# A change to a kernel

A Trainium2 kernel in raw Bass. Each change is traced through the code before it is run; then its result is given, and at the end why.

## The inputs

From the reference program:

~~~python
D_MODEL = 1024
BATCH = 1
SEQ = 256
DEPTH = 1
RET_HEADS = 8
RET_DK = 64
RET_DV = 128
DN_HEADS = 8
DN_DK = 128
DN_DV = 128
CHUNK = 128
SHORT_CONV = 4
FFN_CONV = 3
D_FF = 2816
ROPE_BASE = 10000.0
EPS = 1e-6
GN_EPS = 1e-5
RET_QK = RET_HEADS * RET_DK
RET_V = RET_HEADS * RET_DV
DN_QK = DN_HEADS * DN_DK
DN_V = DN_HEADS * DN_DV
SPLITS = (RET_QK, RET_QK, RET_V, RET_V, DN_QK, DN_QK, DN_V, DN_V, DN_HEADS, DN_HEADS, D_MODEL, D_MODEL)
D_IN = sum(SPLITS)
DN_CONV_CH = 2 * DN_QK + DN_V
DEPTH_2 = 2
N_META = 16
N_MIXERS = 2
EXPAND = 2
D_INNER = EXPAND * D_MODEL
RMS_EPS = 1e-6
N_RWKV_LAYERS = (DEPTH_2 + 1) // 2
N_MLA_LAYERS = DEPTH_2 // 2
RWKV_HEAD = 64
RWKV_HEADS = D_INNER // RWKV_HEAD
DECAY_LORA = 64
AAA_LORA = 64
RWKV_WIDTHS = (D_INNER, D_INNER, D_INNER, D_INNER, DECAY_LORA, AAA_LORA)
N_LERP = len(RWKV_WIDTHS)
RWKV_IN = sum(RWKV_WIDTHS)
GN_EPS_2 = 64e-5
MLA_HEADS = 16
QK_NOPE = 128
QK_ROPE = 64
V_HEAD = 128
Q_LORA = 512
KV_LORA = 256
Q_BLOCK = 128
def setup_inputs(seed=0):
    out = dict(first_inputs(seed))
    for name, value in second_inputs(seed + 1).items():
        if name != "x":
            out[name + "_2"] = value
    return out
def setup_inputs(seed=0):
    import zlib
    import numpy as np
    out = dict(_drawn_inputs(seed))
    spreads = {}
    factors = {'ffn_conv_b': 3.617,
     'rwkv_k_k_2': 3.21,
     'rwkv_ln_w_2': 2.977,
     'mla_q_norm_2': 5.043,
     'mla_kv_norm_2': 3.786,
     'rwkv_ln_b_2': 3.705}
    for name, (base, spread) in spreads.items():
        noise = np.random.default_rng([zlib.crc32(name.encode()), seed]).standard_normal(out[name].shape)
        drawn = base * np.exp(spread * noise) if base else spread * noise
        out[name] = __import__('jax').numpy.asarray(drawn.astype(out[name].dtype))
    for name, factor in factors.items():
        out[name] = (out[name] * factor).astype(out[name].dtype)
    return out
~~~

## The kernel

This version passes the check below. Parts that the changes do not touch are left out, as marked.

~~~python
from contextlib import ExitStack
import numpy as np
import concourse.bass as bass
from concourse import mybir
F32 = mybir.dt.float32
F32R = mybir.dt.float32r
ALU = mybir.AluOpType
ACT = mybir.ActivationFunctionType
AX_X = mybir.AxisListType.X
P = 128
D = 1024
DT = D // P
T1 = 256
META = 16
T2 = T1 + META
H1 = 8
CH = 128
DFF = 2816
FT = DFF // P
# ... lines 20 to 22 left out
RCH = [(0, META), (META, CH), (META + CH, CH)]
INNER = 2048
IT = INNER // P
AH = 16
LEVELS = 7
EPS = 1e-6
GN_EPS = 1e-5
# ... lines 30 to 35 stand in the diff
UP_EARLY = 4
FFN_END = 2064 + (FT + DT) * T1
W_HI_RW, XG_LO = 15888, 25904
CB = 16
UB = 8
# ... lines 41 to 49 left out
MLA_CKV, MLA_ROPE, MLA_G = 512, 768, 832
def weight_order():
    def tile(w, k, m, off=0):
        return (w, k * P, [(off + m * P, P)])
    def outs(w, off, ms, kt):
        return [tile(w, k, m, off) for m in ms for k in range(kt)]
    def wide(w, k, off):
        return [(w, k * P, [(off + j * P, P)]) for j in range(4)]
    order = []
# ... lines 59 to 79 left out
    for m, k0, k1 in OUT_PIECES:
        order += [tile("rwkv_w_out_2", k, t) for k in range(k0, k1) for t in m]
    order += outs("mla_w_in_2", MLA_CKV, range(2), DT)
    order += [("mla_w_in_2", k * P, [(MLA_ROPE, 64), (MLA_ROPE, 64)]) for k in range(DT)]
    order += outs("mla_w_in_2", 0, range(4), DT)
# ... lines 85 to 96 stand in the diff
RW_OUTS = (8, 1, 1, 8, 1, 8, 1)
RW_AHEAD = 8 + 1 + 1 + 8 + 1 + 7
# ... lines 99 to 102 left out
OUT_PIECES = [((0,), 0, 14), ((1,), 0, 14), ((2,), 0, 14), ((3,), 0, 14), ((4,), 0, 14), (range(5), 14, 15)]
OUT_ENDS = [2, 0, 1, 3, 4]
OUT_PIECES += [((t,), 15, 16) for t in OUT_ENDS] + [((t,), 0, 16) for t in (5, 6, 7)]
OUT_PARTS = len(OUT_PIECES) - 8
# ... lines 107 to 139 left out
    return sum(RET_FILL[x] for x in names[:names.index(slot) + 1])
NBLOCKS = len(weight_order())
NCHUNKS = -(-NBLOCKS // CB)
def ring_slots():
# ... lines 144 to 147 left out
    last = [max((d for d in range(c) if slots[d] == s), default=None) for c, s in enumerate(slots)]
    return slots, times, last
SLOT, TIMES, REPLACES = ring_slots()
# ... lines 151 to 160 left out
def constants():
# ... lines 162 to 190 left out
    lane = np.arange(P) % 64
    ang = (np.arange(T2, dtype=f)[None, :] * inv[lane % 32][:, None]).astype(f).astype(np.float64)
# ... lines 193 to 205 stand in the diff
    same = (i // 64) == (j // 64)
    large = [same & ((i % 64) >> l == (j % 64) >> l) for l in range(1, LEVELS)]
    i = np.arange(META)[None, :]
    small = [(i // 8 == j // 8) & ((i % 8) >> l == (j % 8) >> l) for l in range(1, 4)]
    return np.concatenate(large, axis=1) * 1.0, np.concatenate(small, axis=1) * 1.0
# ... lines 211 to 222 left out
def build(nc, xT, metaT, wstream, vecs, consts, decays, wdbda, wlora, outT):
    ctx = ExitStack()
    with ctx:
# ... lines 226 to 228 left out
        def S(name):
            if name not in sems:
                sems[name] = ctx.enter_context(nc.semaphore(name))
            return sems[name]
# ... lines 233 to 238 left out
        sd = sb("sd", [P, T2])
        rs = sb("rs", [P, T2])
# ... lines 241 to 243 left out
        def part(name, shape, dtype=F32R):
            return over_arena.enter_context(nc.sbuf_tensor(name, shape, dtype))
# ... lines 246 to 253 left out
        with ExitStack() as over_arena:
            part("arena_start", [P, FFN_END], F32)
            w_hi2, w_lo2 = part("w_hi2", [P, HALVES, UB * P]), part("w_lo2", [P, HALVES, UB * P])
            u_hi, u_lo = part("u_hi", [P, DT, T1]), part("u_lo", [P, DT, T1])
            prod_hi, prod_lo = part("prod_hi", [P, FT, T1]), part("prod_lo", [P, FT, T1])
# ... lines 259 to 267 stand in the diff
            part("up_to_w_hi", [P, W_HI_RW - 7 * DT * T2], F32)
            w_hi_rw = part("w_hi_rw", [P, HALVES, UB * P])
            part("up_to_xg_lo", [P, XG_LO - W_HI_RW - HALVES * UB * P], F32)
            xg_lo = part("xg_lo", [P, DT, T2])
            part("up_to_ring", [P, ARENA - XG_LO - DT * T2], F32)
            ring_lo = part("ring_lo", [P, SLOTS * CB * P])
        taken = [0]
        def area(at, *dims, of=None):
            n = int(np.prod(dims))
            assert at + n <= ARENA, (at, n)
            v = (arena if of is None else of)[:, at:at + n]
            if len(dims) == 2:
                v = v.rearrange("p (a b) -> p a b", a=dims[0])
            elif len(dims) == 3:
                v = v.rearrange("p (a b c) -> p a b c", a=dims[0], b=dims[1])
            elif len(dims) == 4:
                v = v.rearrange("p (a b c d) -> p a b c d", a=dims[0], b=dims[1], c=dims[2])
            taken[0] = at + n
            return v
        raw = area(0, 24, T1 + 3)
# ... lines 288 to 361 left out
        sqf = sq[:, :, :].rearrange("p a b -> p (a b)")
# ... lines 363 to 387 left out
        ckv = area(taken[0], 2, T2)
        cqn = area(taken[0], 4, T2)
# ... lines 390 to 405 stand in the diff
            return con[0:rows_, COFF[name]:COFF[name] + n]
        def V(name, t, rows_=P):
            return vec[0:rows_, VOFF[name] + t:VOFF[name] + t + 1]
# ... lines 409 to 423 left out
        def over(ap, n):
            r, c = ap.shape
            return ap.unsqueeze(1).to_broadcast([r, n, c])
# ... lines 427 to 440 left out
        rw_block = ffn_block + (UP_EARLY + ffn_units) * UB
        unit_start += [rw_block + i * UB for i in range(GATES_WHOLE, GATES_FIRST)]
# ... lines 443 to 449 stand in the diff
        def head_units(block):
            return min(rw_end + (block - head_block) // UB + HALVES, len(unit_start))
        def down_units(b):
            return min(up_units + 3 + FT * (b + 1) // UB, ffn_end)
# ... lines 454 to 465 left out
        def unit(i):
            at = ring_at(unit_start[i])
# ... lines 468 to 470 left out
            hi, lo = (w_hi1, w_lo1) if i < first_units else (w_hi2, w_lo2) if i < ffn_end else (w_hi3, w_lo3)
            return whole, hi[:, i % HALVES, :], lo[:, i % HALVES, :], unit_start[i] // CB
        def split_lo(engine, ops, i, signal):
            whole, hi, lo, c = unit(i)
            wait_loaded(engine, c)
            engine.wait_ge(S("w_hi_ready"), i + 1)
            ops.tensor_tensor(lo, whole, hi.bitcast(F32), ALU.subtract).then_inc(S(signal), 1)
        @block.sync
        def _(sp):
# ... lines 480 to 483 left out
            for c in range(NCHUNKS):
                last = REPLACES[c]
                if c == HALF_RING[1]:
                    sp.wait_ge(S("rw_pair_done"), PAIRS)
                if last is not None and last * CB in unit_at and not ffn_end <= unit_at[last * CB] < rw_end:
                    sp.wait_ge(S("w_lo_even"), unit_at[last * CB] // 2 + 1)
                    sp.wait_ge(S("w_lo_odd"), unit_at[last * CB] // 2 + 1)
                elif last is not None:
                    sp.wait_ge(S("proj_done"), last_reader[last])
# ... lines 493 to 505 left out
            for half in range(2):
                sp.wait_ge(S("h_tile"), 32 + 4 * (half + 1))
# ... lines 508 to 510 left out
        def _(pe):
            blk = [0]
            pn = [0]
            seen = [-1]
            def weights(width=1):
# ... lines 516 to 520 left out
                at = ring_at(b)
                blk[0] += width
                return ring[:, at:at + width * P]
            def free_bank():
                if pn[0] >= 2:
                    pe.wait_ge(S("proj_taken"), pn[0] - 1)
# ... lines 527 to 536 left out
            def project_split(x_hi, x_lo, kt, signal=None, base=0, T=T1):
                b = free_bank()
                for k in range(kt):
                    j = (blk[0] - unit_start[0]) % UB
                    i = unit_at[blk[0] - j]
                    if j == 0:
                        pe.wait_ge(S(("w_lo_even", "w_lo_odd")[i % 2]), i // 2 + 1)
                    blk[0] += 1
                    if signal is not None:
                        pe.wait_ge(S(signal), base + k + 1)
                    hi, lo = [x[:, j * P:(j + 1) * P] for x in unit(i)[1:3]]
                    nc.tensor.matmul(b[:, 0:T], hi, x_hi[:, k, :], start=k == 0, stop=False)
                    nc.tensor.matmul(b[:, 0:T], hi, x_lo[:, k, :], start=False, stop=False)
                    ins = nc.tensor.matmul(b[:, 0:T], lo, x_hi[:, k, :], start=False, stop=k == kt - 1)
                    if j == UB - 1 and k != kt - 1:
                        ins.then_inc(S("unit_used"), 1)
                ins.then_inc(S("proj_done"), 1)
            def project_tokens(lhs, kt, spans):
                b0 = blk[0]
                for t, (a, n) in enumerate(spans):
                    blk[0] = b0
                    b = free_bank()
                    for k in range(kt):
                        ins = nc.tensor.matmul(b[0:n, :], lhs(k)[:, a:a + n], weights(4), start=k == 0, stop=k == kt - 1)
                    ins.then_inc(S("proj_done"), 1)
# ... lines 562 to 571 left out
            def project_and_sum(rhs, kt, T, signal=None):
                for m in range(DT + 2):
                    if m < DT:
                        project(rhs, kt, T, None if m else signal)
                    if m >= 2:
                        sum_tile(m - 2, DT, T)
# ... lines 578 to 587 left out
                ins = nc.tensor.matmul(bank[3 + b // 2][:, (b % 2) * T1:(b % 2 + 1) * T1], C("perm"), qkraw[:, b, :],
                                       start=True, stop=True)
# ... lines 590 to 648 left out
                ins = nc.tensor.matmul(bank[3][:, 8 * j:8 * j + 8], rows[0:8, r, c * CH:(c + 1) * CH], C("ident", 8, 8),
                                       start=True, stop=True)
# ... lines 651 to 687 left out
                    nc.tensor.transpose(bank[6][:, m * P:(m + 1) * P], conv[:, 16 + hd, t], C("ident"))
                for m, hd, t in dn_tiles(g):
                    ins = nc.tensor.transpose(bank[7][:, m * P:(m + 1) * P], conv[:, hd, t], C("ident"))
# ... lines 691 to 699 left out
                    ins = nc.tensor.transpose(bank[2][:, m * P:(m + 1) * P], ATd[:, m, :], C("ident"))
# ... lines 701 to 866 left out
            def grams(p, c):
                t0, n = RCH[c]
                t = slice(t0, t0 + n)
                banks = ((5, 6), (2, 3), (4, 7))[c]
                at = 256 if c == 0 else 0
# ... lines 872 to 877 left out
            def turned_grams(p):
                for c in (1, 2, 0):
                    t0, n = RCH[c]
                    at = (320, 0, P)[c]
# ... lines 882 to 886 left out
            def to_tokens(p, c, b):
                t0, n = RCH[c]
                for j, src in enumerate((gin[:, p % 2, 4, :], bk[:, 1, :], bk[:, 0, :])):
                    ins = nc.tensor.transpose(bank[b][0:n, j * P:(j + 1) * P], src[:, t0:t0 + n], C("ident"))
# ... lines 891 to 895 left out
            def chain_z(p, c):
                t0, n = RCH[c]
# ... lines 898 to 917 left out
            def chain_y(p, c):
                t0, n = RCH[c]
# ... lines 920 to 977 left out
                        ins = nc.tensor.transpose(bank[3][:, 2 * P:3 * P], U0w[:, l % 2, 0:P], C("ident"))
# ... lines 979 to 1025 left out
            pe.wait_ge(S("proj_taken"), pn[0] + 1)
# ... lines 1027 to 1038 left out
            for m in range(2 + 1):
                project(u2, DT, T2, None if m else "u_tile", 2 * DT)
            norm(2, T2)
            for _m in range(4):
                project(u2, DT, T2)
# ... lines 1044 to 1087 stand in the diff
                pe.wait_ge(S("at_pT_taken"), hd + 1)
# ... lines 1089 to 1118 stand in the diff
            taken_n = [0]
            parts_done = [0]
            chain = [0]
            def link(ins):
                chain[0] += 1
                ins.then_inc(S("act_chain"), 1)
                act.wait_ge(S("act_chain"), chain[0])
            def take(out, func=ACT.Copy, rows_=slice(0, P), n=T1, **kw):
                i = taken_n[0]
                taken_n[0] += 1
                act.wait_ge(S("proj_done"), i + 1 + parts_done[0])
                nc.scalar.activation(out, bank[i % 2][rows_, 0:n], func, **kw).then_inc(S("proj_taken"), 1)
            norm_n = [0]
            def norm_square(src, slot, T):
                nc.scalar.activation(sq[:, slot, 0:T], src, ACT.Square).then_inc(S("norm_sq"), 1)
            def norm_root(T, width):
                norm_n[0] += 1
                act.wait_ge(S("norm_sum"), norm_n[0])
                nc.scalar.activation(sd[:, 0:T], bank[2][:, 0:T], ACT.Sqrt, bias=eps_col(0), scale=1.0 / width)\
                    .then_inc(S("norm_sd"), 1)
            def norm_of_h(base, T):
                for t in range(DT):
                    if base is not None:
                        act.wait_ge(S("h_tile"), base + t + 1)
# ... lines 1143 to 1145 left out
            def split_hi(upto):
                while split[0] < min(upto, len(unit_start)):
                    i = split[0]
                    split[0] += 1
                    whole, hi, _, c = unit(i)
# ... lines 1151 to 1153 left out
                    nc.scalar.activation(hi, whole, ACT.Copy).then_inc(S("w_hi_ready"), 1)
            def root_table():
                nc.scalar.activation(eps_col(3), eps_col(0), ACT.Sqrt)
            def take_for_sum(outs, base):
                root_table()
                for b in range(DT + 1):
# ... lines 1160 to 1163 left out
                    if b >= 1:
                        act.wait_ge(S("h_tile"), base + b)
                        norm_square(h[:, b - 1, META:], b - 1, T1)
                        nc.scalar.activation(hg[:, b - 1, :], h[:, b - 1, META:], ACT.Copy, scale=V("g_ffn", b - 1))\
# ... lines 1168 to 1181 stand in the diff
            act.wait_ge(S("x_loaded"), 16)
            act.wait_ge(S("con_first"), 16)
            norm_of_h(None, T1)
            def round_u(ts):
                for t in ts:
                    act.wait_ge(S("u_tile"), t + 1)
# ... lines 1188 to 1204 left out
            def take_conv(b):
# ... lines 1206 to 1210 left out
                nc.scalar.activation(conv[:, b, :], bank[i % 2][:, 0:T1], ACT.Copy, scale=w).then_inc(S("proj_taken"), 1)
# ... lines 1212 to 1221 left out
            for b in range(8):
# ... lines 1223 to 1229 left out
                elif b == 3:
# ... lines 1231 to 1233 left out
                    nc.scalar.activation(sd[0:8, 0:1], V("a_log", 0, 8), ACT.Exp).then_inc(S("row_ln"), 1)
# ... lines 1235 to 1242 left out
            for hd in range(H1):
# ... lines 1244 to 1246 left out
                if hd == 2:
                    act.wait_ge(S("proj_taken"), 44)
# ... lines 1249 to 1253 left out
            nc.scalar.activation(rows[0:8, 4, :], rows[0:8, 2, :], ACT.Exp).then_inc(S("rows_exp"), 1)
            for g in range(4):
# ... lines 1256 to 1261 left out
                nc.scalar.activation((rn2, rn2b)[g % 2], bank[2 + 4 * (g % 2)][:, :], ACT.Sqrt, bias=eps_col(1)).then_inc(S("ret_sd"), 1)
# ... lines 1263 to 1266 left out
            for n in range(8):
# ... lines 1268 to 1275 left out
                nc.scalar.activation((rn2, rn2b)[n % 2], bank[3][:, :], ACT.Sqrt, bias=eps_col(0)).then_inc(S("l2_sd"), 1)
# ... lines 1277 to 1279 left out
                else:
                    act.wait_ge(S("proj_taken"), taken_n[0])
# ... lines 1282 to 1292 left out
            def dn_tokens(g):
                act.wait_ge(S("dn_grams"), g + 1)
                for i in range(2):
# ... lines 1296 to 1300 left out
                    ins = nc.scalar.activation(kbg[:, i, :], bank[7][:, (2 * i + 1) * P:(2 * i + 2) * P], ACT.Copy,
                                               scale=cols[:, 40 + hd:41 + hd])
# ... lines 1303 to 1356 left out
                        act.wait_ge(S("u_tile"), DT + t + 1)
# ... lines 1358 to 1361 left out
            def take_up(m, j):
# ... lines 1363 to 1367 left out
                nc.scalar.activation(upc[:, s, :], bank[i % 2][:, 0:T1], ACT.Identity, scale=V("ffn_conv_w", 2 * 44 + j * FT + m),
                                     bias=V("ffn_conv_b", j * FT + m)).then_inc(S("proj_taken"), 1)
# ... lines 1370 to 1397 left out
                act.wait_ge(S("h_tile"), DT + b + 1)
# ... lines 1399 to 1406 left out
            def scale(dst, row, t):
# ... lines 1408 to 1504 left out
            def deviation(p):
# ... lines 1506 to 1508 left out
                nc.scalar.activation(sdn, bank[6][:, 0:T2], ACT.Sqrt, bias=eps_col(2)).then_inc(S("rw_sd"), 1)
# ... lines 1510 to 1525 left out
            act.wait_ge(S("rw_zeroed"), 3)
# ... lines 1527 to 1605 left out
            for b in range(2):
                take_and_square(ckv[:, b, :], b)
            take(kr[:, 0, :], n=T2)
            norm_root(T2, 256)
# ... lines 1610 to 1616 stand in the diff
                    norm_root(T2, 512)
                    split_hi(rw_end + 1)
# ... lines 1619 to 1677 stand in the diff
            V_ = nc.vector
            def link(ins):
                chain[0] += 1
                ins.then_inc(S("dve_chain"), 1)
                dve.wait_ge(S("dve_chain"), chain[0])
# ... lines 1683 to 1693 left out
            V_.memset(raw[:, :, 0:3], 0.0).then_inc(S("raw_zeroed"), 1)
            dve.wait_ge(S("x_loaded"), 16)
            dve.wait_ge(S("vec_loaded"), 16)
            for t in range(DT):
                V_.tensor_scalar(xm[:, t, :], h[:, t, META:], V("g_mix", t), None, ALU.mult).then_inc(S("hg_ready"), 1)
# ... lines 1699 to 1701 left out
            def split_even(upto):
                while 2 * evens[0] < min(upto, len(unit_start)):
                    split_lo(dve, V_, 2 * evens[0], "w_lo_even")
                    evens[0] += 1
# ... lines 1706 to 1710 left out
            for t in range(DT):
                dve.wait_ge(S("u_tile"), t + 1)
# ... lines 1713 to 1717 left out
            cosb, sinb = C("cos", T1), C("sin", T1)
# ... lines 1719 to 1727 left out
            V_.tensor_tensor(qk, qk, qkraw, ALU.add).then_inc(S("qk_ready"), 1)
# ... lines 1729 to 1745 left out
            for s, first in enumerate(CONV_FROM):
                ahead = 4 + 8 * (s + 1) + 2
                split_even(ahead)
                dve.wait_ge(S("proj_taken"), 12 + 8 * (s + 1))
                for n, tap in enumerate((0, 1, 2)):
                    split_even(min(ahead + 2 * n + 2, first_units))
                    for b in range(8):
                        w = V("dn_conv_w", tap * 24 + first + b)
                        src, dst = raw[:, 8 * s + b, tap:tap + T1], conv[:, 8 * s + b, :]
# ... lines 1755 to 1827 left out
                link(V_.tensor_tensor(Ea, ATd, over(C("pair"), 4), ALU.mult))
                V_.tensor_tensor(first_halves(Upd[1]), by_bit1(Ea), by_bit1(over(C("ident"), 4)), ALU.add).then_inc(S("dn_step"), 1)
# ... lines 1830 to 1868 left out
                V_.tensor_tensor(gd[:, b, :], gd[:, b, :], bank[b % 2][:, 0:T1], ALU.mult).then_inc(S("proj_taken"), 1)
# ... lines 1870 to 1876 left out
                    V_.tensor_tensor(h[:, b, META:], h[:, b, META:], outs[:, b, :], ALU.add).then_inc(S("h_tile"), 1)
# ... lines 1878 to 1891 left out
                    dve.wait_ge(S("h_tile"), DT)
# ... lines 1893 to 1903 left out
                dve.wait_ge(S("u_tile"), DT + t + 1)
# ... lines 1905 to 1909 left out
            for m in range(FT + 1):
# ... lines 1911 to 1919 left out
                if m < FT:
# ... lines 1921 to 1929 left out
                    for tap in range(2):
                        for j in range(2):
                            w = V("ffn_conv_w", tap * 44 + j * FT + m)
                            src, dst = up[:, s + j, tap:tap + T1], upc[:, s + j, :]
# ... lines 1934 to 1972 left out
                                        op0=ALU.mult, op1=ALU.mult).then_inc(S("h_tile"), 1)
# ... lines 1974 to 2088 left out
            for p in range(PAIRS):
# ... lines 2090 to 2107 left out
                        V_.tensor_tensor(first_halves(Up[1]), by_bit1(GG[:, p % 2, :, 0:P]), by_bit1(over(C("ident"), 4)), ALU.add)
# ... lines 2109 to 2114 left out
                dve.wait_ge(S("proj_taken"), p0 + rw_at(p, R_BONUS) + 1)
# ... lines 2116 to 2171 left out
                chain_state(PAIRS - 1, c)
            scale_norm(PAIRS - 1)
# ... lines 2174 to 2188 stand in the diff
            dve.wait_ge(S("h_tile"), 4 * DT)
            norm([u[:, t, :] for t in range(DT)], [h[:, t, :] for t in range(DT)],
                 [V("norm_pre_2", 8 + t) for t in range(DT)], T2, "u_tile")
            norm([ckvn[:, t, :] for t in range(2)], [ckv[:, t, :] for t in range(2)],
                 [V("mla_kv_norm_2", t) for t in range(2)], T2, "lat_ready")
            cosb, sinb = C("cos", T2), C("sin", T2)
            dve.wait_ge(S("kr_swapped"), 1)
            link(V_.tensor_tensor(kr[:, 1, :], kr[:, 0, :], cosb, ALU.mult))
            link(V_.tensor_tensor(kr[:, 0, :], bank[3][:, 0:T2], sinb, ALU.mult))
            V_.tensor_tensor(kr[:, 1, :], kr[:, 1, :], kr[:, 0, :], ALU.add).then_inc(S("kr_ready"), 1)
            norm([cqn[:, t, :] for t in range(4)], [cq[:, t, :] for t in range(4)],
# ... lines 2200 to 2257 stand in the diff
        def _(pool):
            for i in range(1, first_units, 2):
                split_lo(pool, nc.gpsimd, i, "w_lo_odd")
            pool.wait_ge(S("ret_decayed"), 8)
            nc.gpsimd.memset(U0w, 0.0).then_inc(S("rw_zeroed"), 1)
            pool.wait_ge(S("rw_zeroed"), 1)
            nc.gpsimd.memset(A20p, 0.0).then_inc(S("rw_zeroed"), 1)
            pool.wait_ge(S("rw_zeroed"), 2)
            nc.gpsimd.memset(T0, 0.0).then_inc(S("rw_zeroed"), 1)
            pool.wait_ge(S("rw_zeroed"), 3)
            pool.wait_ge(S("proj_done"), 92 + 2 * FT + DT)
            nc.gpsimd.memset(lo[64:128, 0, :], 0.0).then_inc(S("lo_zeroed"), 1)
            pool.wait_ge(S("lo_zeroed"), 1)
# ... lines 2271 to 2276 stand in the diff
def gemm_sizes():
    n = [DT] * 8 + [0, 4 * DT] * 2 + [DT] * 56 + [DT] * 8 + [14, 2] + [DT] * 14 + [DT] * (2 * FT) + [FT] * 8
    n += [2 * DT - 1, 1] + [DT] * (PAIRS - 1)
# ... lines 2280 to 2287 stand in the diff
    from concourse.bass_utils import run_bass_kernel_spmd as _run
    a = {k: np.asarray(v) for k, v in inputs.items()}
    two = {k: (v[0] if v.ndim == 3 else v) for k, v in a.items()}
    stream = np.zeros((NCHUNKS, P, CB, P), np.float32)
    for b, (w, r0, pieces) in enumerate(weight_order()):
        at = 0
# ... lines 2294 to 2323 left out
~~~

## The check

Each version is built for the chip and then run in the instruction-level simulator with its race detector on. The run must end, and the outputs must be finite and agree with the reference within bounds. A version can fail by a data race, a semaphore race, a deadlock, NaN or inf, wrong values, a read of memory that it has not written, or a refusal by the build. The simulator fills memory that was never written with NaN and refuses most reads of bytes that still belong to an earlier tile.

## Change 1, to the kernel above

~~~diff
--- before.py
+++ after.py
@@ -30,6 +30,7 @@
 GN_EPS_2 = 64e-5
 DECAY_C = float(np.exp(-0.5))
 SCALE_A = float(192 ** -0.5)
+SCORES = META + CH + T2
 ARENA = 31872
 AT_QK, AT_SCORES, AT_COLS = 14408, 20552, 26104
 MLA_END = 16240
@@ -85,12 +86,18 @@
     for g in range(4):
         for k in range(2):
             order += [("mla_w_kv_up_2", k * P, [((4 * g + j) * 256 + 128, P)]) for j in range(4)]
-    for h in range(AH):
-        if h % 2 == 0:
-            order += [("mla_w_q_up_2", k * P, [(h * 192 + 128, 64), (h * 192 + 320, 64)]) for k in range(4)]
-        order += [("mla_w_q_up_2", k * P, [(h * 192, P)]) for k in range(4)]
-        order += [("mla_w_kv_up_2", k * P, [(h * 256, P)]) for k in range(2)]
+    def queries_keys(h):
+        r = [("mla_w_q_up_2", k * P, [(h * 192 + 128, 64), (h * 192 + 320, 64)]) for k in range(4)]
+        for i in (h, h + 1):
+            r += [("mla_w_q_up_2", k * P, [(i * 192, P)]) for k in range(4)]
+            r += [("mla_w_kv_up_2", k * P, [(i * 256, P)]) for k in range(2)]
+        return r
+    order += queries_keys(0)
+    for h in range(0, AH, 2):
         order += outs("mla_w_in_2", MLA_G, [h], DT)
+        if h + 2 < AH:
+            order += queries_keys(h + 2)
+        order += outs("mla_w_in_2", MLA_G, [h + 1], DT)
     order += outs("mla_w_out_2", 0, range(8), IT)
     return order
 R_K, R_W, R_A, R_R, R_KK, R_V, R_BONUS = range(7)
@@ -193,13 +200,10 @@
     sign = np.where(lane < 32, -1.0, 1.0)[:, None]
     out["cos"], out["sin"] = np.cos(ang), np.sin(ang) * sign
     neg = -3.0e38
-    m = np.zeros((P, 384))
-    m[:, 0:128] = np.where(j >= i, 0, neg)
-    m[:, 256:384] = m[:, 0:128]
+    m = np.zeros((P, SCORES))
+    m[:, META:META + P] = np.where(j >= i, 0, neg)
+    m[:, SCORES - P:] = m[:, META:META + P]
     out["amask"] = m
-    m = np.zeros((P, T2))
-    m[:META, 256:] = np.where(j >= i, 0, neg)[:META, :META]
-    out["amask2"] = m
     return out
 def pair_masks():
     i, j = np.arange(P)[None, :], np.arange(P)[:, None]
@@ -259,9 +263,9 @@
         with ExitStack() as over_arena:
             part("arena_start2", [P, MLA_END], F32)
             w_hi3, w_lo3 = part("w_hi3", [P, HALVES, UB * P]), part("w_lo3", [P, HALVES, UB * P])
-            cqn_hi, cqn_lo = part("cqn_hi", [P, 4, T2]), part("cqn_lo", [P, 4, T2])
+            cqn_hi, cqn_lo = part("cqn_hi", [P, 4, T1]), part("cqn_lo", [P, 4, T1])
             ckvn_hi, ckvn_lo = part("ckvn_hi", [P, 2, T2]), part("ckvn_lo", [P, 2, T2])
-            u2_hi, u2_lo = part("u2_hi", [P, DT, T2]), part("u2_lo", [P, DT, T2])
+            u2_hi, u2_lo = part("u2_hi", [P, DT, T1]), part("u2_lo", [P, DT, T1])
         with ExitStack() as over_arena:
             x_lo, x_hi = part("x_lo", [P, 3, DT, T2]), part("x_hi", [P, 3, DT, T2])
             xg_hi = part("xg_hi", [P, DT, T2])
@@ -390,16 +394,15 @@
         ckvn = area(taken[0], 2, T2)
         kr = area(taken[0], 2, T2)
         vt = area(taken[0], 3, INNER)
-        om = area(taken[0], AH, T2)
-        qr = area(taken[0], 2, 3, T2)
-        nm = area(taken[0], 2, 12)
-        atanh = area(taken[0], T2)
+        om = area(taken[0], AH, T1)
+        qr = area(taken[0], 2, 3, T1)
+        nm = area(taken[0], 2, 8)
+        atanh = area(taken[0], T1)
         assert taken[0] <= MLA_END
         hin = uf[:, 0:6 * T2].rearrange("p (a b c) -> p a b c", a=2, b=3)
-        pr = sqf[:, 0:768].rearrange("p (a b) -> p a b", a=2)
-        pr2 = sqf[:, 768:768 + 2 * T2].rearrange("p (a b) -> p a b", a=2)
-        pT = sqf[:, 768 + 2 * T2:768 + 2 * T2 + 864].rearrange("p (a b) -> p a b", a=2)
-        mo2 = area(3808, DT, T2)
+        pr = sqf[:, 0:2 * SCORES].rearrange("p (a b) -> p a b", a=2)
+        pT = sqf[:, 2 * SCORES:2 * SCORES + 1280].rearrange("p (a b) -> p a b", a=2)
+        mo2 = area(3808, DT, T1)
         mo = area(3 * DT * T2, DT, T2)
         bank = [ctx.enter_context(nc.psum_tensor(f"bank{i}", [P, 512], F32)) for i in range(8)]
         def C(name, n=P, rows_=P):
@@ -443,7 +446,7 @@
         unit_start += [rw_block + (i + 1) * UB for i in range(GATES_FIRST, PAIRS + 3 * PAIRS)]
         rw_pairs, rw_end = ffn_end + PAIRS - GATES_WHOLE, len(unit_start)
         assert rw_block % CB == 0 and HALF_RING[0] * CB > rw_block and rw_end % 2 == 0
-        head_block = NBLOCKS - 8 * IT - sum([4 * (hd % 2 == 0) + 4 + 2 + DT for hd in range(AH)])
+        head_block = NBLOCKS - 8 * IT - 4 * UB * (AH // 2)
         unit_start += list(range(head_block, NBLOCKS - 8 * IT, UB))
         assert head_block % CB == 0 and ffn_end % 2 == 0
         unit_at = {b: i for i, b in enumerate(unit_start)}
@@ -1044,44 +1047,49 @@
             nc.tensor.matmul(bank[3][:, 0:T2], C("perm"), kr[:, 0, :], start=True, stop=True).then_inc(S("kr_swapped"), 1)
             pe.wait_ge(S("lat_ready"), 2)
             for g in range(4):
-                project_tokens(lambda k: ckvn[:, k, :], 2, [(0, P), (P, P), (2 * P, META)])
+                project_tokens(lambda k: ckvn[:, k, :], 2, RCH)
                 if g == 0:
                     norm(4, T2, 2)
             in_ready = {}
-            def project_q(hd):
-                if hd % 2 == 0:
-                    project_split(cqn_hi, cqn_lo, 4, T=T2)
-                    raw = pn[0]
-                project_split(cqn_hi, cqn_lo, 4, T=T2)
-                if hd % 2 == 0:
-                    pe.wait_ge(S("proj_taken"), raw)
-                    nc.tensor.matmul(bank[2][:, 0:T2], C("perm"), qr[:, (hd // 2) % 2, 0, :], start=True, stop=True)\
-                        .then_inc(S("qr_swapped"), 1)
-            def project_k(hd):
+            q_hi, q_lo = cqn_hi, cqn_lo
+            def project_rope_q(pair):
+                project_split(q_hi, q_lo, 4)
+                raw = pn[0]
+                project_split(q_hi, q_lo, 4)
+                return raw
+            def swap_q(pair, raw):
+                pe.wait_ge(S("proj_taken"), raw)
+                nc.tensor.matmul(bank[2][:, 0:T1], C("perm"), qr[:, pair % 2, 0, :], start=True, stop=True)\
+                    .then_inc(S("qr_swapped"), 1)
+            def project_k_q_k(pair):
                 project_split(ckvn_hi, ckvn_lo, 2, T=T2)
-                in_ready[hd] = pn[0]
-            def scores(hd):
-                q, k = hin[:, hd % 2, 0, :], hin[:, hd % 2, 1, :]
-                r = slice(64 * (hd % 2), 64 * (hd % 2) + 64)
-                qrot, krot = qr[r, (hd // 2) % 2, 2, :], kr[r, 1, :]
-                pe.wait_ge(S("proj_taken"), in_ready[hd])
-                pe.wait_ge(S("qr_ready"), hd // 2 + 1)
-                if hd >= 1:
-                    pe.wait_ge(S("at_masked"), hd)
-                for o, q0, nq, nk in ((bank[3][:, 0:128], 0, P, 128), (bank[3][:, 128:384], P, P, 256), (bank[4][0:META, 0:T2], 2 * P, META, T2)):
-                    nc.tensor.matmul(o, q[:, q0:q0 + nq], k[:, 0:nk], start=True, stop=False)
-                    ins = nc.tensor.matmul(o, qrot[:, q0:q0 + nq], krot[:, 0:nk], start=False, stop=True)
-                ins.then_inc(S("at_scores"), 1)
+                project_split(q_hi, q_lo, 4)
+                project_split(ckvn_hi, ckvn_lo, 2, T=T2)
+                in_ready[pair] = pn[0]
+            def project_gate():
+                project_split(u2_hi, u2_lo, DT)
+            def scores(pair):
+                pe.wait_ge(S("proj_taken"), in_ready[pair])
+                pe.wait_ge(S("qr_ready"), pair + 1)
+                if pair >= 1:
+                    pe.wait_ge(S("at_masked"), 2 * pair)
+                for at, q0, nk in ((0, 0, META + CH), (META + CH, P, T2)):
+                    for j in range(2):
+                        nc.tensor.matmul(bank[3 + j][:, at:at + nk], hin[:, j, 0, q0:q0 + P], hin[:, j, 1, 0:nk], start=True, stop=False)
+                    for j in range(2):
+                        r = slice(64 * j, 64 * j + 64)
+                        ins = nc.tensor.matmul(bank[3 + j][:, at:at + nk], qr[r, pair % 2, 2, q0:q0 + P], kr[r, 1, 0:nk],
+                                               start=False, stop=True)
+                        if q0:
+                            ins.then_inc(S("at_scores"), 1)
             def transpose_probs(hd):
-                pb = hd % 2
+                p = pr[:, hd % 2, :]
                 pe.wait_ge(S("at_probs"), hd + 1)
                 if hd >= 1:
                     pe.wait_ge(S("at_pT_taken"), hd)
-                for o, src, n in ((bank[6][:, 0:128], pr[:, pb, 0:128], P), (bank[6][:, 128:256], pr[:, pb, 128:256], P),
-                                  (bank[6][:, 256:272], pr2[0:META, pb, 0:128], META),
-                                  (bank[6][:, 272:400], pr[:, pb, 256:384], P), (bank[6][:, 400:416], pr2[0:META, pb, 128:256], META),
-                                  (bank[6][0:META, 416:432], pr2[0:META, pb, 256:272], META)):
-                    ins = nc.tensor.transpose(o, src, C("ident", n, n))
+                for o, at in ((bank[6][:, 0:P], META), (bank[6][:, P:2 * P], 2 * META + CH), (bank[6][:, 2 * P:3 * P], SCORES - P),
+                              (bank[5][:, 0:P], 0), (bank[5][:, P:2 * P], META + CH)):
+                    ins = nc.tensor.transpose(o, p[:, at:at + P], C("ident"))
                 ins.then_inc(S("at_pT"), 1)
             def values(hd):
                 pb = hd % 2
@@ -1089,30 +1097,37 @@
                 if hd >= 1:
                     pe.wait_ge(S("at_o_taken"), hd)
                 v = slice(hd * P, (hd + 1) * P)
-                nc.tensor.matmul(bank[7][:, 0:T2], vt[:, 0, v], pT[:, pb, 0:T2], start=True, stop=False)
-                nc.tensor.matmul(bank[7][:, P:T2], vt[:, 1, v], pT[:, pb, 272:416], start=False, stop=False)
-                nc.tensor.matmul(bank[7][:, 2 * P:T2], vt[0:META, 2, v], pT[0:META, pb, 416:432], start=False, stop=True)\
+                nc.tensor.matmul(bank[7][:, 0:T1], vt[:, 1, v], pT[:, pb, 0:T1], start=True, stop=False)
+                nc.tensor.matmul(bank[7][:, P:T1], vt[:, 2, v], pT[:, pb, T1:3 * P], start=False, stop=False)
+                nc.tensor.matmul(bank[7][:, 0:T1], vt[:, 0, v], pT[:, pb, 3 * P:], start=False, stop=True)\
                     .then_inc(S("at_o"), 1)
-            pe.wait_ge(S("mla_lo"), 2 + DT + 4)
-            project_q(0)
-            project_k(0)
-            project_split(u2_hi, u2_lo, DT, T=T2)
+            pe.wait_ge(S("mla_lo"), 2 + 4)
+            raw = project_rope_q(0)
+            project_k_q_k(0)
+            swap_q(0, raw)
             pe.wait_ge(S("kr_ready"), 1)
-            for hd in range(AH):
-                scores(hd)
-                if hd >= 1:
-                    transpose_probs(hd - 1)
-                if hd + 1 < AH:
-                    project_q(hd + 1)
-                if hd >= 1:
-                    values(hd - 1)
-                if hd + 1 < AH:
-                    project_k(hd + 1)
-                    project_split(u2_hi, u2_lo, DT, T=T2)
-            transpose_probs(AH - 1)
-            values(AH - 1)
+            pe.wait_ge(S("mla_lo"), 2 + 4 + DT)
+            for pair in range(AH // 2):
+                a, b = 2 * pair, 2 * pair + 1
+                more = pair + 1 < AH // 2
+                scores(pair)
+                project_gate()
+                transpose_probs(a)
+                if more:
+                    raw = project_rope_q(pair + 1)
+                else:
+                    project_gate()
+                values(a)
+                if more:
+                    swap_q(pair + 1, raw)
+                transpose_probs(b)
+                if more:
+                    project_k_q_k(pair + 1)
+                values(b)
+                if more:
+                    project_gate()
             pe.wait_ge(S("at_o_taken"), AH)
-            project_and_sum(lambda k: om[:, k, :], IT, T2)
+            project_and_sum(lambda k: om[:, k, :], IT, T1)
             assert blk[0] == NBLOCKS
         @block.scalar
         def _(act):
@@ -1168,14 +1183,14 @@
                             .then_inc(S("hg_ready"), 1)
                 split_hi(first_units + 2)
                 norm_root(T1, D)
-            def take_and_square(out, slot, b=None, **kw):
+            def take_and_square(out, slot, b=None, T=T2, **kw):
                 i = taken_n[0]
                 taken_n[0] += 1
                 if b is None:
                     b = bank[i % 2]
                 act.wait_ge(S("proj_done"), i + 1 + parts_done[0])
-                norm_square(b[:, 0:T2], slot, T2)
-                nc.scalar.activation(out, b[:, 0:T2], ACT.Copy, **kw).then_inc(S("proj_taken"), 1)
+                norm_square(b[:, 0:T], slot, T)
+                nc.scalar.activation(out, b[:, 0:T], ACT.Copy, **kw).then_inc(S("proj_taken"), 1)
             act.dma_start(h[:, :, 0:META], metaT).then_inc(S("wl_loaded"), 16)
             act.wait_ge(S("raw_zeroed"), 1)
             nc.scalar.activation(sd[:, 0:1], raw[:, 0, 0:1], ACT.Sqrt)
@@ -1610,7 +1625,9 @@
             for b in range(4):
                 take_and_square(cq[:, b, :], 2 + b)
             for g in range(4):
-                for t, n in ((0, P), (1, P), (2, META)):
+                if g == 0:
+                    act.wait_ge(S("rw_zeroed"), 4)
+                for t, (_, n) in enumerate(RCH):
                     take(vt[0:n, t, g * 512:(g + 1) * 512], rows_=slice(0, n), n=512)
                 if g == 0:
                     act.wait_ge(S("lat_ready"), 2)
@@ -1619,59 +1636,69 @@
                     for t in range(2):
                         nc.scalar.activation(ckvn_hi[:, t, :], ckvn[:, t, :], ACT.Copy).then_inc(S("mla_hi"), 1)
                 if g == 1:
-                    for t in range(DT):
-                        nc.scalar.activation(u2_hi[:, t, :], u[:, t, :], ACT.Copy).then_inc(S("mla_hi"), 1)
-                if g == 2:
                     for t in range(4):
                         act.wait_ge(S("cq_ready"), t + 1)
-                        nc.scalar.activation(cqn_hi[:, t, :], cqn[:, t, :], ACT.Copy).then_inc(S("mla_hi"), 1)
+                        nc.scalar.activation(cqn_hi[:, t, :], cqn[:, t, META:], ACT.Copy).then_inc(S("mla_hi"), 1)
+                if g == 2:
+                    for t in range(DT):
+                        nc.scalar.activation(u2_hi[:, t, :], u[:, t, META:], ACT.Copy).then_inc(S("mla_hi"), 1)
                     split_hi(rw_end + HALVES)
             def split_ahead():
                 split_hi(head_units(int(starts[taken_n[0] + 1 + parts_done[0]])))
-            def take_q(hd):
-                if hd % 2 == 0:
+            def take_rope_q(pair):
+                split_ahead()
+                take(qr[:, pair % 2, 0, :])
+                split_ahead()
+                take(hin[:, 0, 0, 0:T1])
+            def take_k_q_k(pair):
+                for out, n in ((hin[:, 0, 1, :], T2), (hin[:, 1, 0, 0:T1], T1), (hin[:, 1, 1, :], T2)):
                     split_ahead()
-                    take(qr[:, (hd // 2) % 2, 0, :], n=T2)
-                split_ahead()
-                take(hin[:, hd % 2, 0, :], n=T2)
-            def take_k_gate(hd):
-                split_ahead()
-                take(hin[:, hd % 2, 1, :], n=T2)
+                    take(out, n=n)
+            def take_gate(hd):
                 split_ahead()
                 if hd >= 2:
                     act.wait_ge(S("at_o_taken"), hd - 1)
                 i = taken_n[0]
                 taken_n[0] += 1
                 act.wait_ge(S("proj_done"), i + 1 + parts_done[0])
-                nc.scalar.activation(hin[:, hd % 2, 2, :], bank[i % 2][:, 0:T2], ACT.Copy)
+                nc.scalar.activation(hin[:, hd % 2, 2, 0:T1], bank[i % 2][:, 0:T1], ACT.Copy)
                 if hd >= 1:
                     act.wait_ge(S("at_gated"), hd)
-                nc.scalar.activation(atanh, bank[i % 2][:, 0:T2], ACT.Tanh, scale=0.5).then_inc(S("proj_taken"), 1)
+                nc.scalar.activation(atanh, bank[i % 2][:, 0:T1], ACT.Tanh, scale=0.5).then_inc(S("proj_taken"), 1)
+            def exponential(hd):
+                pb = hd % 2
+                act.wait_ge(S("at_max"), hd + 1)
+                for i, cut in enumerate((slice(0, META + CH), slice(META + CH, SCORES))):
+                    ins = nc.scalar.activation(pr[:, pb, cut], pr[:, pb, cut], ACT.Exp, scale=SCALE_A, bias=nm[:, pb, 2 + i:3 + i],
+                                               accum_out=nm[:, pb, 4 + i:5 + i])
+                ins.then_inc(S("at_exp"), 1)
             def take_pT(hd):
                 pb = hd % 2
                 act.wait_ge(S("at_pT"), hd + 1)
-                nc.scalar.activation(pT[:, pb, 0:416], bank[6][:, 0:416], ACT.Copy)
-                nc.scalar.activation(pT[0:META, pb, 416:432], bank[6][0:META, 416:432], ACT.Copy).then_inc(S("at_pT_taken"), 1)
-            take_q(0)
-            take_k_gate(0)
-            for hd in range(AH):
-                pb = hd % 2
-                if hd >= 1:
-                    take_pT(hd - 1)
-                if hd + 1 < AH:
-                    take_q(hd + 1)
-                act.wait_ge(S("at_max"), hd + 1)
-                nc.scalar.activation(pr[:, pb, 0:128], pr[:, pb, 0:128], ACT.Exp, scale=SCALE_A, bias=nm[:, pb, 3:4], accum_out=nm[:, pb, 6:7])
-                nc.scalar.activation(pr[:, pb, 128:384], pr[:, pb, 128:384], ACT.Exp, scale=SCALE_A, bias=nm[:, pb, 4:5], accum_out=nm[:, pb, 7:8])
-                nc.scalar.activation(pr2[0:META, pb, :], pr2[0:META, pb, :], ACT.Exp, scale=SCALE_A, bias=nm[0:META, pb, 5:6],
-                                     accum_out=nm[0:META, pb, 8:9]).then_inc(S("at_exp"), 1)
-                if hd + 1 < AH:
-                    take_k_gate(hd + 1)
-            take_pT(AH - 1)
+                nc.scalar.activation(pT[:, pb, 0:3 * P], bank[6][:, 0:3 * P], ACT.Copy)
+                nc.scalar.activation(pT[:, pb, 3 * P:], bank[5][:, 0:T1], ACT.Copy).then_inc(S("at_pT_taken"), 1)
+            act.wait_ge(S("mla_lo"), 2 + 4 + DT)
+            take_rope_q(0)
+            take_k_q_k(0)
+            for pair in range(AH // 2):
+                a, b = 2 * pair, 2 * pair + 1
+                more = pair + 1 < AH // 2
+                exponential(a)
+                exponential(b)
+                take_gate(a)
+                take_pT(a)
+                if more:
+                    take_rope_q(pair + 1)
+                else:
+                    take_gate(b)
+                take_pT(b)
+                if more:
+                    take_k_q_k(pair + 1)
+                    take_gate(b)
             root_table()
             for b in range(DT):
-                take_and_square(mo2[:, b, :], b, scale=V("norm_post_2", 8 + b))
-            norm_root(T2, D)
+                take_and_square(mo2[:, b, :], b, T=T1, scale=V("norm_post_2", 8 + b))
+            norm_root(T1, D)
         @block.vector
         def _(dve):
             chain = [0]
@@ -2174,15 +2201,16 @@
             finish(PAIRS - 1)
             n1 = p0 + len(RW_OUTS) * PAIRS
             def post(layer):
-                mixed = (mo, mo2)[layer]
+                mixed, t0 = (mo, mo2)[layer], (0, META)[layer]
+                r = rs[:, 0:T2 - t0]
                 norm_n[0] += 1
                 dve.wait_ge(S("norm_sd"), norm_n[0])
-                link(V_.reciprocal(rs[:, :], sd[:, :]))
+                link(V_.reciprocal(r, sd[:, 0:T2 - t0]))
                 dve.wait_ge(S("proj_taken"), (n1, n_all)[layer])
                 for t in range(0, DT, 2):
                     two = slice(t, t + 2)
-                    link(V_.tensor_tensor(mixed[:, two, :], mixed[:, two, :], over(rs[:, :], 2), ALU.mult))
-                    V_.tensor_tensor(h[:, two, :], h[:, two, :], mixed[:, two, :], ALU.add).then_inc(S("h_tile"), 2)
+                    link(V_.tensor_tensor(mixed[:, two, :], mixed[:, two, :], over(r, 2), ALU.mult))
+                    V_.tensor_tensor(h[:, two, t0:], h[:, two, t0:], mixed[:, two, :], ALU.add).then_inc(S("h_tile"), 2)
             n_all = len(gemm_sizes()) - OUT_PARTS
             n1 += 8
             post(0)
@@ -2200,58 +2228,70 @@
                  [V("mla_q_norm_2", t) for t in range(4)], T2, "cq_ready")
             split_even(rw_end + 1)
             n = 0
-            for full, hi, lo_, tiles in ((ckvn, ckvn_hi, ckvn_lo, 2), (u, u2_hi, u2_lo, DT), (cqn, cqn_hi, cqn_lo, 4)):
-                if full is cqn:
+            for full, hi, lo_, tiles in ((ckvn, ckvn_hi, ckvn_lo, 2), (cqn[:, :, META:], cqn_hi, cqn_lo, 4), (u[:, :, META:], u2_hi, u2_lo, DT)):
+                if tiles == 4:
                     dve.wait_ge(S("cq_ready"), 4)
                 for t in range(tiles):
                     n += 1
                     dve.wait_ge(S("mla_hi"), n)
                     V_.tensor_tensor(lo_[:, t, :], full[:, t, :], hi[:, t, :].bitcast(F32), ALU.subtract).then_inc(S("mla_lo"), 1)
             split_even(rw_end + HALVES)
-            def rotate_q(hd):
-                q = qr[:, (hd // 2) % 2]
-                dve.wait_ge(S("qr_swapped"), hd // 2 + 1)
-                link(V_.tensor_tensor(q[:, 1, :], q[:, 0, :], cosb, ALU.mult))
-                link(V_.tensor_tensor(q[:, 0, :], bank[2][:, 0:T2], sinb, ALU.mult))
+            def rotate_q(pair):
+                q = qr[:, pair % 2]
+                dve.wait_ge(S("qr_swapped"), pair + 1)
+                link(V_.tensor_tensor(q[:, 1, :], q[:, 0, :], cosb[:, META:], ALU.mult))
+                link(V_.tensor_tensor(q[:, 0, :], bank[2][:, 0:T1], sinb[:, META:], ALU.mult))
                 V_.tensor_tensor(q[:, 2, :], q[:, 1, :], q[:, 0, :], ALU.add).then_inc(S("qr_ready"), 1)
             def gated(hd):
-                g = hin[:, hd % 2, 2, :]
+                g = hin[:, hd % 2, 2, 0:T1]
                 dve.wait_ge(S("proj_taken"), gate_taken[hd])
                 V_.scalar_tensor_tensor(out=g, in0=atanh, scalar=1.0, in1=g, op0=ALU.add, op1=ALU.mult).then_inc(S("at_gated"), 1)
             def output(hd):
                 dve.wait_ge(S("at_o"), hd + 1)
                 dve.wait_ge(S("at_gated"), hd + 1)
-                V_.scalar_tensor_tensor(out=om[:, hd, :], in0=bank[7][:, 0:T2], scalar=0.5, in1=hin[:, hd % 2, 2, :],
+                V_.scalar_tensor_tensor(out=om[:, hd, :], in0=bank[7][:, 0:T1], scalar=0.5, in1=hin[:, hd % 2, 2, 0:T1],
                                         op0=ALU.mult, op1=ALU.mult).then_inc(S("at_o_taken"), 1)
-            first_head = n1 + 7 + 12
-            gate_taken = [first_head + 3 * (hd + 1) + hd // 2 + 1 for hd in range(AH)]
-            split_even(head_units(int(starts[first_head + 2 + OUT_PARTS])))
-            rotate_q(0)
-            for hd in range(AH):
-                pb = hd % 2
-                split_even(head_units(int(starts[gate_taken[hd] + OUT_PARTS])))
+            def mask(hd):
+                p = pr[:, hd % 2, :]
                 dve.wait_ge(S("at_scores"), hd + 1)
                 if hd >= 2:
                     dve.wait_ge(S("at_pT"), hd - 1)
-                V_.tensor_tensor(pr[:, pb, :], bank[3][:, 0:384], C("amask", 384), ALU.add)
-                V_.tensor_tensor(pr2[0:META, pb, :], bank[4][0:META, 0:T2], C("amask2", T2, META), ALU.add).then_inc(S("at_masked"), 1)
+                V_.tensor_tensor(p, bank[3 + hd % 2][:, 0:SCORES], C("amask", SCORES), ALU.add).then_inc(S("at_masked"), 1)
+            def maximum(hd):
+                pb = hd % 2
                 dve.wait_ge(S("at_masked"), hd + 1)
-                V_.reduce_max(nm[:, pb, 0:1], pr[:, pb, 0:128], axis=AX_X)
-                V_.reduce_max(nm[:, pb, 1:2], pr[:, pb, 128:384], axis=AX_X)
-                link(V_.reduce_max(nm[0:META, pb, 2:3], pr2[0:META, pb, :], axis=AX_X))
-                V_.tensor_scalar(nm[:, pb, 3:5], nm[:, pb, 0:2], -SCALE_A, None, ALU.mult)
-                V_.tensor_scalar(nm[0:META, pb, 5:6], nm[0:META, pb, 2:3], -SCALE_A, None, ALU.mult).then_inc(S("at_max"), 1)
-                if hd + 1 < AH and (hd + 1) % 2 == 0:
-                    rotate_q(hd + 1)
-                if hd >= 1:
-                    output(hd - 1)
-                gated(hd)
+                V_.reduce_max(nm[:, pb, 0:1], pr[:, pb, 0:META + CH], axis=AX_X)
+                link(V_.reduce_max(nm[:, pb, 1:2], pr[:, pb, META + CH:], axis=AX_X))
+                V_.tensor_scalar(nm[:, pb, 2:4], nm[:, pb, 0:2], -SCALE_A, None, ALU.mult).then_inc(S("at_max"), 1)
+            def scaled(hd):
+                pb = hd % 2
                 dve.wait_ge(S("at_exp"), hd + 1)
-                V_.reciprocal(nm[:, pb, 9:11], nm[:, pb, 6:8])
-                link(V_.reciprocal(nm[0:META, pb, 11:12], nm[0:META, pb, 8:9]))
-                V_.tensor_scalar(pr[:, pb, 0:128], pr[:, pb, 0:128], nm[:, pb, 9:10], None, ALU.mult)
-                V_.tensor_scalar(pr[:, pb, 128:384], pr[:, pb, 128:384], nm[:, pb, 10:11], None, ALU.mult)
-                V_.tensor_scalar(pr2[0:META, pb, :], pr2[0:META, pb, :], nm[0:META, pb, 11:12], None, ALU.mult).then_inc(S("at_probs"), 1)
+                link(V_.reciprocal(nm[:, pb, 6:8], nm[:, pb, 4:6]))
+                for i, cut in enumerate((slice(0, META + CH), slice(META + CH, SCORES))):
+                    ins = V_.tensor_scalar(pr[:, pb, cut], pr[:, pb, cut], nm[:, pb, 6 + i:7 + i], None, ALU.mult)
+                ins.then_inc(S("at_probs"), 1)
+            first_head = n1 + 7 + 12
+            last = AH // 2 - 1
+            gate_taken = [first_head + 5 + 7 * (hd // 2) + (1 if hd % 2 == 0 else 7 if hd // 2 < last else 2) for hd in range(AH)]
+            rotate_q(0)
+            for pair in range(AH // 2):
+                a, b = 2 * pair, 2 * pair + 1
+                mask(a)
+                maximum(a)
+                mask(b)
+                maximum(b)
+                scaled(a)
+                if pair >= 1:
+                    gated(a - 1)
+                    output(a - 1)
+                scaled(b)
+                gated(a)
+                split_even(rw_end + 4 * pair + 5)
+                output(a)
+                if pair < last:
+                    rotate_q(pair + 1)
+                split_even(rw_end + 4 * pair + 7)
+            gated(AH - 1)
             output(AH - 1)
             post(1)
         @block.gpsimd
@@ -2271,6 +2311,9 @@
             nc.gpsimd.memset(lo[0:64, 1, :], 0.0).then_inc(S("lo_zeroed"), 1)
             pool.wait_ge(S("lo_zeroed"), 2)
             pool.wait_ge(S("w_lo_odd"), rw_end // 2)
+            pool.wait_ge(S("u_tile"), 3 * DT)
+            nc.gpsimd.memset(vt[:, 0, :], 0.0).then_inc(S("rw_zeroed"), 1)
+            pool.wait_ge(S("rw_zeroed"), 4)
             for i in range(rw_end + 1, len(unit_start), 2):
                 split_lo(pool, nc.gpsimd, i, "w_lo_odd")
 DN_SCALE = 128 ** -0.5
@@ -2280,8 +2323,9 @@
     for p in range(PAIRS):
         n += [DT if RW_OUTS[j] > 1 else 0 for j in rw_order(p)]
     n += [len(m) * (k1 - k0) for m, k0, k1 in OUT_PIECES] + [DT] * 7 + [0, 0, 8] * 4
-    for hd in range(AH):
-        n += ([4] if hd % 2 == 0 else []) + [4, 2, DT]
+    n += [4, 4, 2, 4, 2]
+    for pair in range(AH // 2):
+        n += [DT] + [4, 4, 2, 4, 2] * (pair + 1 < AH // 2) + [DT]
     return n + [IT] * 8
 def kernel(**inputs):
     import concourse.bacc as _bacc
~~~

### Trace

1. Hunks in order.
 - `SCORES` = 16+128+272 = 416.
 - The weight stream groups heads in pairs.
 - `amask` becomes 416 wide and `amask2` goes.
 - `cqn_hi/lo` and `u2_hi/lo` narrow to T1.
 - `om`, `qr`, `nm`, `atanh`, `pr`, `pT` and `mo2` are reshaped.
 - `head_block` uses a new formula.
 - PE: tokens in `RCH` order, pair-wise `scores` in banks 3 and 4, transposes in banks 5 and 6, values in bank 7.
 - ACT: `take_and_square` takes a T, `vt` waits on `rw_zeroed`, u2/cqn rounding swaps, and there is a new pair loop.
 - DVE: `post` by layer, the swapped lo order, and a new pair loop with fixed `split_even` counts.
 - Pool zeroes `vt[:, 0, :]`. `gemm_sizes` follows the pairs.

2. Do stream, sizes and PE calls agree? Stream: 16 blocks of rope 4, q 4, k 2, q 4, k 2; then per pair gate 8, next 16, gate 8. `gemm_sizes` gives `[4, 4, 2, 4, 2]`, then DT, the five, DT. PE runs `project_rope_q` (4,4), `project_k_q_k` (2,4,2), `project_gate`, in that order; the last pair runs two gates. Total 16·8+16·8 = 256 = `4 * UB * (AH // 2)`, and the old sum was 32+224 = 256, so `head_block` does not move. Unit offsets: 0 and 1 for pair 0; then per pair p gate a 4p+2, rope/q 4p+3, k/q/k 4p+4, gate b 4p+5; last 30 and 31. Every 8-block unit here ends on a projection's end, and the `j == 0` wait covers each unit.

3. Does space hold? `pr` takes 832 columns and `pT` 1280, ending at 2112, where the old views ended at 2176. `pT` per slot is 640 = 384+256. The arena views shrink; `mo2` at 3808 is 2048 wide.

4. Is the attention arithmetic right? Block 0 holds keys 0..143 at columns 0..143; block 1 holds keys 0..271 at 144..415. The mask covers 16..143 and 288..415, the diagonal chunks. Transposes: column 16 is chunk 1 for block 0; 2·16+128 = 160 is chunk 1 for block 1; 288 is chunk 2; 0 and 144 begin at the meta keys. `values` adds vt1 over 0:256, vt2 over 128:256, and vt0 over `pT[:, pb, 3 * P:]`. The last uses 128 keys, of which only 16 belong to vt0. Rows 16..127 of `vt[:, 0, :]` must be zero, which the Pool memset provides. Dropping meta queries matters only if the output reads them; `post(1)` updates `h[:, two, META:]` alone and no layer follows.

5. Is that memset ordered? Pool waits `u_tile >= 3 * DT`. PE reads the MLA input with base `2 * DT`, so 24 marks the end of that norm, after `post(0)`, which waited for every RWKV output take. Earlier PE readers of that space are done. ACT waits `rw_zeroed` 4 before its first `vt` take, which writes rows 0..15; PE reads vt after ACT. Nothing in the norm chain waits on Pool, so no cycle appears.

6. `hin` overlays `uf`. Could ACT overwrite u before its lo half is formed? PE now starts at `mla_lo` 6, but ACT waits `2 + 4 + DT` = 14 before `take_rope_q(0)`. DVE reaches 14 from `mla_hi`, raised in the matching order ckvn, cqn, u. PE blocks only on the third projection's bank meanwhile.

7. PSUM in `scores`: bank 3 columns 0:144 then 144:416, bank 4 alike. The second `start=True` clears bits in a bank whose first group has finished, so no partial sum is lost. The 64-row matmuls of j=0 and j=1 use different row tiles and write different banks, which meets the Trainium skill's rule in its PSUM page that different row tiles may not share a bank at once. `at_scores` rises once per j, in order: `mask(a)` reads bank 3 at 2p+1 and `mask(b)` bank 4 at 2p+2. `scores(pair)` waits `at_masked` 2·pair before rewriting them.

8. `pr`/`pT`/`nm` reuse. `mask(2)` waits `at_pT` 1, head 0's transpose. `transpose_probs(hd)` waits `at_pT_taken` hd, covering banks 5 and 6. `take_pT(hd)` follows `at_pT` hd+1, behind `values(hd-2)` on PE, whose matmuls complete in order. `nm` uses 0:2, 2:4, 4:6, 6:8; the dependent steps have `link`, `at_max` or `at_exp` between them.

9. Gates by number. `gate_taken[0]` is base+6: five takes then gate a. `gate_taken[1]` is base+12: plus two, three, one. Head 15 is 5+49+2 = 56, the total. `take_gate(2)` needs `at_o_taken` 1 and `at_gated` 2; `gated(1)` runs after `scaled(2)`, which needs `at_exp` 3, issued before `take_gate(2)` on ACT. `take_gate(15)` needs `at_o_taken` 14 (`output(13)`, pair 7) and `at_gated` 15 (`gated(14)`). `values(1)` needs `output(0)`, which waits only on `values(0)`. No cycle.

10. Weight units on DVE. Gate a of pair 0 is unit 2, and DVE waits for its take in `gated(0)` before `split_even(rw_end + 5)`. Who splits unit 2? Only `split_even(rw_end + HALVES)`; the removed call would also have done it. With `HALVES` 3 that covers 0 and 2; with 2 the kernel would stop there. Its definition is left out. The arena bounds it: FFN 9744+4096+11264 = 25104, plus 2048 per half, within 31872, allows at most 3. `down_units` adds a literal 3 where `head_units` adds `HALVES`, and the kept call after `split_even(rw_end + 1)` does something only at 3. So 3 is the likelier value.

11. Later units with 3: unit 4p+4 needs ACT's `split_ahead` at the last k of pair p, already past. Unit 4p+6 needs the one before the q take of the next pair, which PE reaches after `transpose_probs(a)`, already fed by DVE. `rotate_q(p+1)` before it waits only on `swap_q`. No cycle.

12. `qr` and bank 2: `scores(p)` waits `qr_ready` p+1 before the next swap, so bank 2 is read first. `raw` is now local to the PE function; whether omitted PE lines use the buffer `raw` is not shown, nor how `COFF` sizes `amask`.

13. Tail: `project_and_sum(..., IT, T1)`, `T=T1` and `norm_root(T1, D)` match `rs[:, 0:256]` in `post(1)`. `mo2` overwrites vt0 only after `at_o_taken` 16. `h_tile` counts are unchanged.

14. No fault follows from the printed lines. The riskiest new access is the full-height read of `vt[:, 0, v]`, closed by `act.wait_ge(S("rw_zeroed"), 4)`. The remaining risk is a hang if `HALVES` were 2, or an unseen layout line. The forecast is a pass.

Verdict before the run: it passes the check (chance of passing: 82 in 100).

### Result

The version passed the check.

## Why change 1 passed

A near version failed with a data race:

~~~text
RaceCondition: Single-core race (core 0)
WRITE(u) without proper synchronization with prior op READ(u) which is DVE instruction #1605, but this WRITE is only synchronized with DVE instructions through #1604.
Prior Instruction I-16778 : DVE TensorTensor wait:S[mla_hi]>=7 out=[dt.float32r@u2_lo_set:[[2048, 128], [1, 256]]] in=[dt.float32@u_set+16:[[2176, 128], [1, 256]], dt.float32@u2_hi_set:[[2048, 128], [1, 256]]] op=AluOpType.subtract  update:S[mla_lo]++1
Current Instruction I-13332 : ACT Activation wait:S[proj_done]>=308 out=[dt.float32@u_set:[[2176, 128], [1, 256]]] in=[dt.float32@bank1_set:[[512, 128], [1, 256]], 0, 1, 0] func=ActivationFunctionType.Copy  update:S[proj_taken]++1
~~~

From that version to this one:

~~~diff
--- before.py
+++ after.py
@@ -1678,4 +1678,5 @@
                 nc.scalar.activation(pT[:, pb, 0:3 * P], bank[6][:, 0:3 * P], ACT.Copy)
                 nc.scalar.activation(pT[:, pb, 3 * P:], bank[5][:, 0:T1], ACT.Copy).then_inc(S("at_pT_taken"), 1)
+            act.wait_ge(S("mla_lo"), 2 + 4 + DT)
             take_rope_q(0)
             take_k_q_k(0)
~~~

The easiest place to break is the overlay `hin = uf[:, 0:6 * T2]`: ACT's first takes into `hin` overwrite `u` while DVE may still be forming `u2_lo` from it. Before the change PE waited `mla_lo` at `2 + DT + 4` = 14 ahead of its first query projection, so any take that followed `proj_done` was ordered after all fourteen subtractions. The change puts `u` last in the lo loop and starts PE at `2 + 4` = 6, so `proj_done` now vouches only for `ckvn` and `cqn`.

The added `act.wait_ge(S("mla_lo"), 2 + 4 + DT)` before `take_rope_q(0)` restores the order.

The near version differs by that line alone. Its message pairs DVE I-16778, which waits `mla_hi` at 7 and so is the first `u` tile, with ACT I-13332, which copies 256 columns of `bank1` to the start of `u`. That is the take into `hin[:, 0, 0, 0:T1]`. The read covers columns 16 to 271 and the write 0 to 255, so they overlap. Synchronization "only" through #1604 fits PE's wait at 6: #1605 is the seventh subtraction. The deciding rule, that overlapping accesses on two engines, one of them a write, need synchronization, comes from the message; the Trainium skill's architecture page calls such unsynchronized access a real hazard.

On a chip. No chip run of this version is shown, and a pass in the simulator leaves that open.

The trace in hindsight. The forecast was right, and step 6 decided it with the very wait that the near version lacks.

Step 9 is false in "which waits only on values(0)": `output(0)` also waits `at_gated` at 1, and `split_even(rw_end + 5)` precedes it on DVE. No cycle follows.

Step 11 is false for p of 1 or more in "at the last k of pair p": on the reading its next sentence uses, with `HALVES` 3, the next projection there is gate b, unit 4p+1, reaching only 4p+3. Unit 4p+4 comes with `take_gate(b)` of pair p-1, also past.

Step 10 guessed `HALVES`, and step 11 leaned on it and on the left-out `starts`; the pass rules out 2. It also settles step 12's doubts. Step 13's `vt0` placement rests on left-out lines.

To carry over. When a change lowers a PE wait so projections start earlier, check whether that wait also ordered another engine's later overwrite of an overlaid buffer, and find the direct wait that replaces it.
